# A change to a kernel

A Trainium2 kernel in raw Bass. Each change is traced through the code before it is run; then its result is given, and at the end why.

## The inputs

From the reference program:

~~~python
D_MODEL = 2048
BATCH = 1
SEQ = 256
DEPTH = 1
EPS = 1e-6
NSA_HEAD_DIM = 128
NSA_HEADS = D_MODEL // 256
NSA_KV_GROUPS = 2
NSA_HPG = NSA_HEADS // NSA_KV_GROUPS
NSA_WIDTH = NSA_HEADS * NSA_HEAD_DIM
NSA_KV_WIDTH = NSA_KV_GROUPS * NSA_HEAD_DIM
CMP_BLOCK = 32
CMP_STRIDE = 16
SLC_BLOCK = 64
SLC_TOPK = 16
WINDOW = 512
Q_BLOCK = 128
SEL_BIG = 1e6
RWKV_HEAD_DIM = 64
RWKV_HEADS = D_MODEL // 128
RWKV_WIDTH = RWKV_HEADS * RWKV_HEAD_DIM
W_RANK = 64
A_RANK = 64
G_RANK = 160
LNX_EPS = 64e-5
NSA_COLS = NSA_WIDTH + 6 * NSA_KV_WIDTH + 3 * NSA_HEADS
RWKV_COLS = 3 * RWKV_WIDTH + W_RANK + A_RANK + G_RANK
IN_COLS = NSA_COLS + RWKV_COLS
MIX_WIDTH = NSA_WIDTH + RWKV_WIDTH
MEM_TOKENS = 256
MEM_HEADS = 4
MEM_HEAD_DIM = D_MODEL // MEM_HEADS
N_GROUPS = 4
EXPERTS_PER_GROUP = 8
N_EXPERTS = N_GROUPS * EXPERTS_PER_GROUP
TOP_K_INNER = 2
EXPERT_FF = 256
kernel_name = "hymba_nsa_rwkv7_hiermoe_layer"
~~~

The reference program's inputs, by name, type and shape:

~~~text
x: float32 [1, 256, 2048]
mem: float32 [1, 256, 2048]
ln1_g: float32 [1, 2048]
w_in: float32 [1, 2048, 5944]
cmp_pos_k: float32 [1, 32, 128]
cmp_w1_k: float32 [1, 4096, 128]
cmp_w2_k: float32 [1, 128, 128]
cmp_pos_v: float32 [1, 32, 128]
cmp_w1_v: float32 [1, 4096, 128]
cmp_w2_v: float32 [1, 128, 128]
nsa_norm_g: float32 [1, 1024]
rwkv_mu: float32 [1, 3360]
rwkv_w0: float32 [1, 1024]
rwkv_w_up: float32 [1, 64, 1024]
rwkv_a0: float32 [1, 1024]
rwkv_a_up: float32 [1, 64, 1024]
rwkv_g_up: float32 [1, 160, 1024]
rwkv_k_k: float32 [1, 1024]
rwkv_k_a: float32 [1, 1024]
rwkv_r_k: float32 [1, 16, 64]
rwkv_lnx_g: float32 [1, 1024]
rwkv_lnx_b: float32 [1, 1024]
w_out: float32 [1, 2048, 2048]
ln_mem_g: float32 [1, 2048]
ln2_g: float32 [1, 2048]
wq_mem: float32 [1, 2048, 2048]
wk_mem: float32 [1, 2048, 2048]
wv_mem: float32 [1, 2048, 2048]
wo_mem: float32 [1, 2048, 2048]
ln3_g: float32 [1, 2048]
router_group_w: float32 [1, 2048, 4]
router_group_b: float32 [1, 4]
router_expert_w: float32 [1, 2048, 32]
router_expert_b: float32 [1, 32]
moe_w_gate: float32 [1, 32, 2048, 256]
moe_w_up: float32 [1, 32, 2048, 256]
moe_w_down: float32 [1, 32, 256, 2048]
lnf_g: float32 [2048]
~~~

## The kernel

This version passes the check below. Parts that the changes do not touch are left out, as marked.

~~~python
from contextlib import ExitStack
import concourse.bass as bass
from concourse import mybir
F32 = mybir.dt.float32
F32R = mybir.dt.float32r
I32 = mybir.dt.int32
ALU = mybir.AluOpType
ACT = mybir.ActivationFunctionType
AX = mybir.AxisListType
P = 128
T, D = 256, 2048
NT = T // P
NC = D // P
EPS = 1e-6
HD = 128
NH, NG = 8, 2
# ... lines 17 to 23 left out
SIDES = (tuple(zip(HEADS, HEADS)), tuple(zip(HEADS, HEADS[::-1])))
# ... lines 25 to 39 left out
class Progress:
    def __init__(self, sem, steps):
        self.sem, self.steps, self.n = sem, list(steps), 0
        self.value = {k: i + 1 for i, k in enumerate(self.steps)}
        assert len(self.value) == len(self.steps)
    def at(self, key):
        return self.sem, self.value[key]
    def mark(self, key):
        assert self.steps[self.n] == key, (self.steps[self.n], key)
        self.n += 1
        return self.sem, 1
def decoder_layer(nc, x_in, mem, ln1_g, w_in, cmp_pos_k, cmp_w1_k, cmp_w2_k, cmp_pos_v, cmp_w1_v,
# ... lines 52 to 56 left out
    with ctx:
        def sem(name):
            return ctx.enter_context(nc.semaphore(name))
# ... lines 60 to 64 left out
        def over(name, at, *dims, dtype=F32R):
            return nc.alloc_sbuf_tensor_at(name, [P, *dims], dtype, offset=arena_base + 4 * at)
# ... lines 67 to 87 left out
        hT_at = fixed.at
        hT = fixed.take(NC, T)
        concat_at = fixed.at
# ... lines 91 to 104 left out
        x_slot = over("tokens", start, NT, D, dtype=F32)
        r1 = Region(start, ARENA)
        qT = r1.take(NH, T)
        kvc = r1.take(4, T)
# ... lines 109 to 128 left out
        first_square_junk = over("first_square_junk", -(-r1.at // 8) * 8, NT, D, dtype=mybir.dt.bfloat16)
# ... lines 130 to 143 left out
        HI = 47744
        assert r1.at <= HI
        piece_at = [2 * UN, 2 * UN + 2 * PW, 3 * UN, 3 * UN + 2 * PW, HI + 8 * T, HI - 2 * PW - 384]
        blk = over("compress_blocks", piece_at[-1], 2, CMP, 32, dtype=F32)
        r1.at = piece_at[4] + 2 * PW
# ... lines 149 to 151 left out
        zer = over("zeros", r1.at, P)[:, :]
        r1.take(P)
        diag_at = r1.at
        dg = over("norm_diagonals", diag_at, NT, P, dtype=F32)
# ... lines 156 to 158 left out
        kmT = r2.take(NC, T)
        vm = r2.take(NT, D)
        keep2 = r2.at
        biasw = r2.take(2, T)
        hc = r2.take(2, 32)
        hc2 = r2.take(2, 32)
        hc3 = r2.take(2, 32)
        w2 = r2.take(2, P)
        kcmp = r2.take(32)
        vcmp = r2.take(2, P)
        sm_at = r2.at
        sm = r2.take(2, 2 * T + 16)
        pr = r2.take(2, 2 * T + 16)
        pT = r2.take(2, 5, P)
        ya = r2.take(NT, NH * HD)
        w1_home = (kmT.rearrange("p c t -> p (c t)"), over("compress_v_weights", sm_at, UN, dtype=F32)[:, :])
        assert sm_at + UN <= r2.at
        mxs = r2.take(2, 4)
        sums = r2.take(2, 4)
        coef = r2.take(2, 4)
# ... lines 179 to 184 stand in the diff
        rwkv_hi = over("rwkv_outputs_hi", start, NC // 2, T)
        square_junk = over("square_junk", start + NC // 2 * T, NT, D, dtype=mybir.dt.bfloat16)
        assert start + NC * T <= nsa_end
        x = r3.take(NT, D)
        x_end = r3.at
        mp = r3.take(2, 2, T)
        mpT = r3.take(2, 2, T)
        mst = r3.take(2, 2, 8)
        query_factor, query_minus = r3.take(2), r3.take(2)
        oT = concatT
        qmT = over("memory_queries", start, NC, T, dtype=F32)
        HU = UN // 2
        entries_end = start + NC * 2 * T
        assert entries_end + NT * 2 * T <= keep2 - UN
        units_at = (keep2 - UN, 0, UN, 2 * UN, 3 * UN, concat_at, ARENA - UN, hT_at)
        expert_unit = [over(f"expert_unit{i}", at, UN, dtype=F32)[:, :] for i, at in enumerate(units_at)]
        h3 = over("h3_by_chunk", start, NC, 2, NT, P)
        hs = over("entries_by_expert", start, NC, 2 * T, dtype=F32)
        r5 = Region(x_end, ARENA - UN)
        lnp, rb = r5.take(NC), r5.take(36)
        hs_pair = over("pair_entries", -(-r5.at // 8) * 8, NC, P, dtype=F32)
# ... lines 206 to 211 left out
        r5.at = -(-r5.at // 8) * 8
        def take_over(name, *dims):
            v = over(name, r5.at, *dims)
            r5.take(*dims)
            return v
        late_square_junk = over("late_square_junk", entries_end, 2, NT, 512, dtype=mybir.dt.bfloat16)
# ... lines 218 to 220 left out
        tTs = over("hidden_turned", entries_end + 2 * NT * P, 2, 2, P, dtype=F32)
        G = over("slot_onehots", r5.at, NT, 4 * CAP, dtype=F32)
        r5.take(NT, 4 * CAP)
        Gt = over("scatter_onehots", entries_end, 2, NT, P)
        G_all = over("entry_onehots", entries_end, NT, 2 * T)
# ... lines 226 to 243 left out
        lspl = [over(f"loop_split{i}", at, 2, HU) for i, at in
                enumerate((2 * UN, 3 * UN, ARENA - 2 * UN, ARENA - UN))]
        over_hT, over_concat = over("act_over_hT", hT_at, NC, T), over("act_over_concat", concat_at, NC, T)
        lnf = expert_unit[unit_of(NPAIR - 1, 0, 0) % NSLOT][:, 0:D]
        final_junk = over("final_square_junk", units_at[unit_of(NPAIR - 1, 0, 0) % NSLOT] + D, 8, 512,
# ... lines 249 to 275 left out
        bank = [banks[:, i, :] for i in range(8)]
# ... lines 277 to 293 left out
        nsa_order = [[("q", 0)], [("q", 1)], [], [("kc", 0), ("vc", 0), ("q", 2), ("q", 3), ("ks", 0), ("kw", 0),
                                                  ("vs", 0), ("vw", 0)]]
        nsa_col = {("q", i): 256 * i for i in range(4)}
        nsa_col.update({("kc", 0): 1024, ("vc", 0): 1280, ("ks", 0): 1536, ("vs", 0): 1792,
                        ("kw", 0): 2048, ("vw", 0): 2304})
        FIRST = len(units)
        for g in range(NGRP):
            if g + 1 < NGRP:
                rkv(g + 1)
            for key in nsa_order[g]:
                units.append((key, win, nsa_col[key]))
        NW = len(units)
        wkm = wk_mem[0].rearrange("(c p) n -> p c n", p=P)
        wvm = wv_mem[0].rearrange("(c p) n -> p c n", p=P)
        mem_units = [("mk", i) for i in range(8)] + [("mv", i) for i in range(8)]
        for w, i in mem_units:
            units.append(((w, i), wkm if w == "mk" else wvm, i * UC))
        NU = len(units)
        PIECES = 4 * NU
        WPIECES = 4 * NW
        MPIECES = PIECES - WPIECES
        keys = [k for k, _, _ in units]
        index = {k: n for n, k in enumerate(keys)}
# ... lines 317 to 321 left out
        piece_hi, piece_lo, piece_read = sem("piece_hi"), sem("piece_lo"), sem("piece_read")
        s_first = sem("first_unit_low_chunks_loaded")
        s_prm, s_ln1 = sem("params_loaded"), sem("first_gain_loaded")
        s_up = sem("up_loaded")
        s_gates = sem("gate_weights_loaded")
        s_mem = [sem(f"mem_tile{tt}_loaded") for tt in range(NT)]
        s_w2 = sem("w2_loaded")
        s_x = sem("x_loaded")
        x_tile = [sem(f"x_tile{tt}_loaded") for tt in range(NT)]
        s_w1 = [sem(f"compress_weights{i}_loaded") for i in range(2)]
        s_late = sem("late_params_loaded")
        s_out = sem("out_stored")
        dve_self, act_self, pool_self = sem("dve_self"), sem("act_self"), sem("pool_self")
        class Chain:
            def __init__(self, eng, s):
                self.eng, self.s, self.n = eng, s, 0
            def __call__(self, ins):
                self.n += 1
# ... lines 340 to 346 stand in the diff
        act_c = Progress(sem("act_params"), ["tm"])
        LV = range(1, 6)
        FLIPPED = ((0, 1), (0, 2), (1, 2), (0, 1), (0, 1))
        def away(lv, c):
            return sum(c in chunks for chunks in FLIPPED[:lv - 1]) % 2
        def inverse_at(lv, c, pi):
            return 4 * (pi ^ away(lv, c)) + c if lv else 2 * c + pi
        def turned_inverse_at(lv, c, pi):
            if lv == 0:
                return 2 * c + pi
            same = c in FLIPPED[lv - 1]
            return 4 * same + 2 * sum((d in FLIPPED[lv - 1]) == same for d in range(c)) + pi
        def level_banks(lv):
            return [2 + 2 * ((lv - 1 + i) % 3) for i in range(3)]
        TURNED = (lambda g: ("trb", g, 0), lambda g: ("trb", g, 1), lambda g: ("trv", g), lambda g: ("Z0", g))
        pe_rw = Progress(sem("pe_rwkv"), [
# ... lines 363 to 369 left out
        act_rw = Progress(sem("act_rwkv"), [
# ... lines 371 to 374 left out
        dve_rw = Progress(sem("dve_rwkv"), [
# ... lines 376 to 382 left out
        pool_rw = Progress(sem("pool_rwkv"), [
# ... lines 384 to 390 left out
        act_n = Progress(sem("act_norm"), [k for n in NORMS + ("nf",) for k in ([("n1", q, tt) for tt in range(NT) for q in ("sq", "sqrt")]
                                               if n == "n1" else ([] if n in SUMMED else [(n, "sq")]) + [(n, "sqrt")])])
        dve_n = Progress(sem("dve_norm"), [k for n in NORMS for k in
# ... lines 394 to 400 left out
        act_h1 = Progress(sem("tokens_hi"), range(8))
        act_mh = Progress(sem("mem_hi"), range(8))
        dve_ml = Progress(sem("mem_lo"), range(8))
        pe_n = Progress(sem("pe_norm"), [(n, f) for n in NORMS for f in range(fills[n])])
        HT = [(h, tt) for h in range(NH) for tt in range(NT)]
        NHT = len(HT)
        pe_a = Progress(sem("pe_nsa"), ["h", "sum", "kv"] + [
# ... lines 408 to 410 left out
        dve_a = Progress(sem("dve_nsa"), ["cube", "gelu", "kcmp"] + [
            k for i in range(NHT) for k in (("m", i), ("p", i))])
        act_a = Progress(sem("act_nsa"), ["hcw", "hc", "th"] + [
# ... lines 414 to 416 left out
        pool_a = Progress(sem("pool_nsa"), ["blk"])
# ... lines 418 to 425 left out
        def loop_source(wv_, n, i, s):
            if n == 1:
                return wv_[:, :, bass.ds((2 * i + s) * UC, UC)]
            k = NC // 2 * (s ^ (n == 0))
            return wv_[:, k:k + NC // 2, bass.ds((2 * i) * UC, WC)]
# ... lines 431 to 434 left out
        pe_m = Progress(sem("pe_mem"), [k for w, h in MEM_ORDER
                                        for k in ([(w, h, 0), (w, h, 1)] if w == "s" else [(w, h)])])
        dve_m = Progress(sem("dve_mem"), [k for h in range(MH) for k in
                                          [("m", h, 0), ("m", h, 1), ("p", h, 0), ("p", h, 1)]])
        act_m = Progress(sem("act_mem"), [k for w, h in MEM_ORDER
# ... lines 440 to 446 left out
        pe_r = Progress(sem("pe_router"), ["flat", "logits", "pos", "cnt"])
        dve_r = Progress(sem("dve_router"), ["flat", "h3lo", "goh", "chosen", "routed", "gd", "all0", "all", "base", "posm", "m2", "ovi", "weights"])
        act_r = Progress(sem("act_router"), [("h3hi", i) for i in range(NLU // 2)] + ["flat", "ge", "e2"])
# ... lines 450 to 474 left out
        def part(f):
# ... lines 476 to 479 left out
        GAPS.append(32 * NW - sum(GAPS))
        def raw_unit(n):
            if keys[n] == "misc2":
                return slot(n % 2)[:, 0:NC * 56].rearrange("p (c n) -> p c n", n=56)
            return unit_kc(n % 2)
        def raw_piece(p):
            n, i = divmod(p, 4)
            if keys[n] == "misc2" or keys[n][0] in TOKMAJOR:
                return raw_unit(n)[:, 4 * i:4 * i + 4, :]
            return raw_unit(n)[:, 8 * (i % 2):8 * (i % 2) + 8, i // 2 * P:i // 2 * P + P]
        def piece_buffer(p):
            m = p - WPIECES
            if m < NPW:
                return pieces[p % NPW]
            return pieces[NPW if m % NPB == NPW else (WPIECES + m % NPB) % NPW]
        def piece_earlier(p):
            return p - (NPW if p < WPIECES + NPW else NPB)
        def piece_turn(p):
            return {1: 1, 3: 2}[p] if p < 4 else p - 1
        def read_turn(p):
            return {1: 3, 2: 2}.get(p, p + 1)
        def piece_half(p, part):
            n = p // 4
            if keys[n] == "misc2":
                return piece_buffer(p)[:, part, 0:4 * 56].rearrange("p (c n) -> p c n", n=56)
            return piece_buffer(p)[:, part, :].rearrange("p (c n) -> p c n", n=UC if keys[n][0] in TOKMAJOR else P)
# ... lines 506 to 517 left out
        def h3_part(part, tt, i):
            return h3[:, :, part, tt, P // PAIRS * i:P // PAIRS * (i + 1)]
# ... lines 520 to 527 left out
        def _(sp):
            def load(n):
                key, src, c0 = units[n]
                if n >= 2:
                    sp.wait_ge(piece_lo, 4 * (n - 2) + 2)
                    if n == 2:
                        sp.wait_ge(*pool_c.at(("first", 2)))
                if key == "misc2":
# ... lines 536 to 544 left out
            for half, landed in enumerate((s_first, raw_full[0])):
# ... lines 546 to 572 left out
            for n in range(2, NW):
# ... lines 574 to 579 left out
            load(NW)
            for i, (w) in enumerate((cmp_w1_k, cmp_w1_v)):
                sp.dma_start(w1_home[i].rearrange("p (l f) -> p l f", l=CMP),
                             w[0].rearrange("(l d) f -> d l f", d=HD)).then_inc(s_w1[i], 16)
            for i, w in enumerate((cmp_w2_k, cmp_w2_v)):
                sp.dma_start(w2[:, i, :], w[0]).then_inc(s_w2, 16)
            for n in range(NW + 1, NU):
                load(n)
            def load_unit(expert, kind, i, full):
                if kind < 2:
                    for gu, src in enumerate((moe_w_gate, moe_w_up)):
                        w = src[0, bass.ds(expert, 1)].rearrange("e (p c) n -> p (e c) n", p=P)
                        sp.dma_start(gate_up_unit(i)[:, gu], w[:, kind * (NC // 2):kind * (NC // 2) + NC // 2, :])\
                            .then_inc(full, 16)
                else:
                    w = moe_w_down[0, bass.ds(expert, 1)].rearrange("e (c p) n -> p (e c) n", p=P)
# ... lines 596 to 600 left out
            for n, (_, w) in enumerate(LOOPS):
                wv_ = w.rearrange("(c p) n -> p c n", p=P)
                if n == 0:
                    for s in range(2):
                        sp.wait_ge(piece_lo, 4 * (NU - 2 + s) + 2)
# ... lines 606 to 700 left out
            with sp.If(nov > 0):
                with sp.Fori(0, ROUNDS - 1) as r:
                    with sp.Fori(0, NPAIR) as j:
                        v = r * NPAIR + j
                        sp.wait_ge(over_done, v + 1)
                        for kind in range(3):
                            for e in range(2):
                                load_unit(j * 2 + e, kind, 2 * kind + e + 1, over_full)
            for f in range(8):
                tt, q = divmod(f, 4)
                cs = slice(q * (D // 4), q * (D // 4) + D // 4)
                sp.wait_ge(*dve_n.at(("nf", "out", f)))
                sp.dma_start(out[0, tt * P:tt * P + P, cs], x[:, tt, cs]).then_inc(s_out, 16)
            sp.wait_ge(s_out, 128)
        @block.tensor
        def _(pe):
# ... lines 717 to 732 stand in the diff
                if key == "misc2":
                    c = 4 * (r // 8) + r % 8
                    if r % 8 >= 4:
                        return
                    for t, (x_, w_) in enumerate(PASSES):
                        mm = pe.matmul(b[0:56, 0:T], w(w_)[:, c % 4, :], hidden_x(x_, c),
                                       start=c + t == 0, stop=c == NC - 1 and t == 2)
                    if r % 8 == 3:
                        mm.then_inc(piece_read, 1)
                    return
                if key[0] in TOKMAJOR:
                    if r == 0:
                        pe.matmul(b2(n % 2, 4), zer, bc(zer.unsqueeze(1), 4, P), start=True, stop=False)
                    half = k % 8 // 4
                    c = 4 * (p % 4) + k % 4
                    for x_, w_ in PASSES:
                        mm = pe.matmul(b[:, half * UC:half * UC + UC], hidden_x(x_, c)[:, half * P:half * P + P],
                                       w(w_)[:, k % 4, :], start=False, stop=r == 2 * NC - 1 and x_ == 1)
                else:
                    half, c = divmod(r, NC)
                    for t, (x_, w_) in enumerate(PASSES):
                        mm = pe.matmul(b[:, half * T:half * T + T], w(w_)[:, k % 8, :], hidden_x(x_, c),
                                       start=c + t == 0 and n > 0, stop=c == NC - 1 and t == 2 and n + half > 0)
                if k % 8 == 7:
                    mm.then_inc(piece_read, 1)
            def pieces_of(p):
                return lambda part: piece_half(p, part)
            filling = Filling(GAPS, 0, 32 * NW)
# ... lines 761 to 763 left out
            def norm_transpose(name, f, src, by, free, place=part):
# ... lines 765 to 773 left out
            def token_transpose(name, f, added, free):
                tt, c4 = part(f)
                pe.wait_ge(out_loop, added + f + 3)
# ... lines 777 to 790 left out
            def first_products(c0, passes):
                for c in range(c0, c0 + 4):
                    for x_, w_ in passes:
                        mm = pe.matmul(bank[0][:, 0:T], piece_half(0, w_)[:, c, :], hidden_x(x_, c), start=False, stop=False)
# ... lines 795 to 800 left out
            first_products(0, PASSES[0:2])
            first_transpose(6)
            pe.wait_ge(*act_h1.at(3))
            first_products(4, PASSES[0:2])
            first_transpose(7)
            first_products(0, PASSES[2:])
            first_products(4, PASSES[2:]).then_inc(piece_read, 1)
# ... lines 808 to 816 left out
            for n in range(FIRST):
                if n:
                    gap()
                if n == FIRST - 2:
                    pe.wait_ge(*act_proj.at("misc2"))
# ... lines 822 to 838 left out
            for g in range(NGRP):
# ... lines 840 to 885 left out
                def turned(lv, b):
                    for n in range(4):
                        for pi in range(2):
                            for r, o in SIDES[pi]:
                                if lv < 3:
                                    l, rr = BK[r, n % 2, pi, chunk(2 * lv - 2 + n // 2)], ident[r, r]
                                elif lv == 3:
# ... lines 893 to 897 left out
                for lv in LV:
# ... lines 899 to 905 left out
                    for c in range(NCH):
                        for pi in range(2):
                            e, s = divmod(inverse_at(lv, c, pi), 4)
# ... lines 909 to 920 left out
                    if lv < 5:
                        for c in range(NCH):
                            for pi in range(2):
                                e, s = divmod(inverse_at(lv, c, pi), 4)
# ... lines 925 to 931 left out
                    for c_pair in zip(*flipped_last):
                        for pi in range(2):
                            for c in c_pair:
                                e, s = divmod(turned_inverse_at(lv, c, pi), 4)
# ... lines 936 to 941 left out
                for c in range(NCH):
                    tt, c2 = divmod(c, 2)
# ... lines 944 to 1027 left out
            for f in range(8):
                norm_transpose("nm", f, vm, None, lambda i: dve_ml.at(i))
# ... lines 1030 to 1038 left out
            filling2 = Filling(GAPS2, 8 * WPIECES, 8 * PIECES)
# ... lines 1040 to 1051 left out
            def nsa_scores(i):
# ... lines 1053 to 1059 left out
                lhs = qT[:, h, tt * P:tt * P + P]
# ... lines 1061 to 1089 left out
                                  start=n == 0, stop=False)
                        n += 1
                pe.matmul(o, t_[:, 4, :], vcmp[:, h // 4, :], start=False, stop=True)\
                  .then_inc(*pe_a.mark(("o", i)))
            for i in range(NHT + 2):
                if i < NHT:
                    nsa_scores(i)
                    gap2()
                if 0 < i <= NHT:
                    nsa_transposes(i - 1)
                    gap2()
                if i > 1:
                    nsa_values(i - 2)
                    gap2()
            gap2()
            pe.wait_ge(*dve_n.at(("na", "scaled")))
# ... lines 1106 to 1111 stand in the diff
                    pe.wait_ge(out_loop, n * NLU + max(2, 2 * q))
                    for s in range(2):
                        for h in range(2):
                            pe.wait_ge(loop_lo, 4 * q + 2 * (NLU * n + s) + h + 1)
                            pe.wait_ge(src_lo, src_ready[s])
                            for half in range(2):
                                b = bank[2 * (q % 2) + half][:, :]
                                for c in range(NC // 4):
                                    cc = NC // 2 * (s ^ turn) + NC // 4 * h + c
                                    for k, (x_, y_) in enumerate(PASSES):
                                        end = s + h == 2 and c == NC // 4 - 1 and k == 2
                                        mm = pe.matmul(b, src(x_, cc)[:, half * P:half * P + P],
                                                       lspl[2 * s + h][:, y_, c * WC:c * WC + WC],
                                                       start=s + h + c + k == 0, stop=end)
                                if s + h == 2 and half == 0:
                                    mm.then_inc(pe_first, 1)
                        mm.then_inc(pe_loop, 1)
            def turned_part(h, half, c0, passes, first=False, last=False):
                for c in range(c0, c0 + NC // 4):
                    for k, (x_, y_) in enumerate(passes):
                        at = c * UC + half * P
                        mm = pe.matmul(bank[half][:, 0:UC], lspl[h][:, y_, at:at + P], normed(x_, NC // 2 * h + c),
                                       start=first and c + k == 0, stop=last and c == NC // 2 - 1 and k == 2)
                return mm
            def looped_first(n, moved):
# ... lines 1137 to 1141 left out
                turned_part(0, 0, 0, PASSES[0:2], first=True)
                moved(5)
                turned_part(0, 1, 0, PASSES[0:2], first=True)
                for half in range(2):
                    turned_part(0, half, 0, PASSES[2:])
                moved(6)
                pe.wait_ge(src_hi, SRC_N2 + 4)
                for half in range(2):
                    turned_part(0, half, 4, PASSES[0:2])
                moved(7)
                for half in range(2):
                    turned_part(0, half, 4, PASSES[2:])
                pe.wait_ge(loop_lo, 2 * NLU * n + 2)
                for c0 in (0, 4):
                    pe.wait_ge(src_lo, SRC_N2 + (6 if c0 == 0 else 8))
                    for half in range(2):
                        mm = turned_part(1, half, c0, PASSES, last=c0 == 4)
                mm.then_inc(pe_loop, 1)
            def looped_turned(n, src, src_ready):
                for s in range(1, 2):
                    pe.wait_ge(out_loop, n * NLU + s + 1)
                    for h in range(2):
                        pe.wait_ge(loop_lo, 2 * (NLU * n + s) + h + 1)
                        for half in range(2):
                            for c in range(NC // 2):
                                for k, (x_, y_) in enumerate(PASSES):
                                    at = c * UC + half * P
                                    mm = pe.matmul(bank[2 * s + half][:, 0:UC], lspl[2 * s + h][:, y_, at:at + P],
                                                   src(x_, NC // 2 * h + c),
                                                   start=h + c + k == 0, stop=h == 1 and c == NC // 2 - 1 and k == 2)
                    mm.then_inc(pe_loop, 1)
                with pe.Fori(1, NLU // 2) as i:
                    for s in range(2):
                        pe.wait_ge(out_loop, n * NLU + s + 1 + 2 * i)
                        for h in range(2):
                            pe.wait_ge(loop_lo, 4 * i + 2 * (NLU * n + s) + h + 1)
                            pe.wait_ge(src_lo, src_ready[h])
                            for half in range(2):
                                b = bank[2 * s + half][:, 0:UC]
                                for c in range(NC // 2):
                                    for k, (x_, y_) in enumerate(PASSES):
                                        at = c * UC + half * P
                                        mm = pe.matmul(b, lspl[2 * s + h][:, y_, at:at + P], src(x_, NC // 2 * h + c),
                                                       start=h + c + k == 0, stop=h == 1 and c == NC // 2 - 1 and k == 2)
                        mm.then_inc(pe_loop, 1)
            def mixed(x_, c):
                if x_:
                    return over_concat[:, c, :]
                return over_hT[:, c, :] if c < NC // 2 else rwkv_hi[:, c - NC // 2, :]
            def normed(x_, c):
                return (over_concat, over_hT)[x_][:, c, :]
# ... lines 1193 to 1195 left out
            def memory_scores(h):
                if h == 0:
                    pe.wait_ge(out_loop, 2 + 2 * NLU)
                for tt in range(NT):
                    if h >= 2:
                        pe.wait_ge(*act_m.at(("e", h - 2, tt)))
                    for j in range(4):
                        mm = pe.matmul(score_bank(h, tt)[:, 0:T], qmT[:, 4 * h + j, tt * P:tt * P + P],
                                       kmT[:, 4 * h + j, :], start=j == 0, stop=j == 3)
# ... lines 1205 to 1214 left out
            def memory_values(h):
# ... lines 1216 to 1219 left out
                elif h >= 2:
# ... lines 1221 to 1227 left out
            for what, h in MEM_ORDER:
                if what == "s":
                    memory_scores(h)
                elif what == "t":
# ... lines 1232 to 1271 left out
            def gather(c, tiles=range(NT)):
                if c >= 4:
                    pe.wait_ge(act_hs if c % 2 else dve_hs, (c - 4) // 2 + 1)
                for tt in tiles:
                    for part in range(2):
                        mm = pe.matmul(bank[gather_bank(c)][:, :], h3[:, c, part, tt, :], G_all[:, tt, :],
                                       start=tt + part == 0, stop=tt + part == 2)
# ... lines 1279 to 1287 left out
            def pair_slots(p):
# ... lines 1289 to 1294 left out
                elif p:
# ... lines 1296 to 1303 left out
            def gate_up(p, q):
# ... lines 1305 to 1313 left out
                elif p == 1:
                    pe.wait_ge(pool_pair, max(q, 1))
                elif q % 2 == 0:
# ... lines 1317 to 1321 left out
                elif (p, q) in ((0, 0), (1, 0), (0, 2)):
# ... lines 1323 to 1346 left out
            def late_down(p, q):
# ... lines 1348 to 1351 left out
                elif q == 0:
# ... lines 1353 to 1369 left out
            def scatter(p, q):
                for f in (2 * q, 2 * q + 1):
# ... lines 1372 to 1375 left out
                    elif f < 2:
# ... lines 1377 to 1467 left out
        def _(act):
# ... lines 1469 to 1480 left out
            def copy_out(n):
                key = keys[n]
                act.wait_ge(piece_read, 4 * n + 4)
                i = n % 2
                if key == "misc":
                    ins = nc.scalar.copy(zraw[:, 0:2, 1:T + 1], b2(i))
                elif key == "misc2":
                    nc.scalar.copy(zraw[0:32, 3, 1:T + 1], bank[i][0:32, 0:T])
                    ins = A(gate_rows[32:56, :], bank[i][32:56, 0:T], ACT.Tanh, scale=0.5)
                elif key[0] == "rkv":
                    act.wait_ge(*(dve_rw.at(("mix", key[1] - 1)) if key[1] else dve_c.at("mixm")))
                    ins = nc.scalar.copy(zraw[:, 2 * key[2]:2 * key[2] + 2, 1:T + 1], b2(i))
                else:
                    j = key[1]
                    if key[0] in ("vs", "vw"):
                        dst = vsw[:, ("vs", "vw").index(key[0])]
# ... lines 1497 to 1503 stand in the diff
                ins.then_inc(*act_proj.mark(key))
            def ready(func, k):
                A(warmed[:, 2 * k:2 * k + 2], warm, func)
            act.wait_ge(*pool_c.at("warm"))
            ready(ACT.Sqrt, 0)
            for tt in range(NT):
                act.wait_ge(x_tile[tt], 16)
                A(first_square_junk[:, tt, :], x_slot[:, tt, :], ACT.Square, accum_out=rms_s[:, tt:tt + 1])\
                    .then_inc(*act_n.mark(("n1", "sq", tt)))
                act.wait_ge(*dve_n.at(("n1", "var", tt)))
                A(rms_s[:, tt:tt + 1], rms_r[:, tt:tt + 1], ACT.Sqrt).then_inc(*act_n.mark(("n1", "sqrt", tt)))
            act.wait_ge(*dve_c.at("ln1"))
            def normed_hi(name, f, gain, dst, place=part):
                tt, c4 = place(f)
                act.wait_ge(*pe_n.at((name, f)))
                for j in range(4):
                    c = 4 * c4 + j
                    ins = A(dst(c)[:, tt * P:tt * P + P], bank[4 + f % 4][:, j * P:j * P + P], ACT.Copy, scale=col(gain + c))
                return ins
            def chunk_hi(c):
                return hid_hi[c // 8][:, c % 8, :]
            def piece_rounded(p):
                n, i = divmod(p, 4)
                if i == 0 or p == 1:
                    act.wait_ge(raw_full[n % 2], 16 * (n // 2 + 1))
                    if keys[n] == "misc2":
                        act.wait_ge(s_gates, 16)
                if p == WPIECES + NPW:
                    act.wait_ge(*pe_a.at("h"))
                elif piece_earlier(p) >= 0:
                    act.wait_ge(piece_read, read_turn(piece_earlier(p)))
                nc.scalar.copy(piece_half(p, 0), raw_piece(p)).then_inc(piece_hi, 1)
            filling = Filling(GAPS, 0, 32 * NW)
            def gap():
                old, new = filling.step()
                for p in range(old // 8, new // 8):
                    if p + NPW < WPIECES + 4:
                        piece_rounded(p + NPW)
                    if p % 4 == 3:
                        copy_out(p // 4)
# ... lines 1544 to 1556 left out
            for g in range(NGRP):
# ... lines 1558 to 1578 left out
                for lv in LV:
                    if lv < 5:
                        _, x_bank, turned_bank_ = level_banks(lv)
                        act.wait_ge(*pe_rw.at(("X", g, lv, 0)))
                        nc.scalar.copy(X[:, 0].rearrange("p a b c -> p a (b c)"), banks[:, x_bank:x_bank + 2, 0:4 * CH])\
# ... lines 1584 to 1589 left out
                        nc.scalar.copy(dst, banks[:, turned_bank_:turned_bank_ + 2, 0:4 * CH]
# ... lines 1591 to 1594 left out
                for c in range(NCH):
                    if c:
                        act.wait_ge(*pe_rw.at(("Z", g, c)))
                        nc.scalar.copy(flat(Zs), bank[2][:, 0:2 * CH]).then_inc(*act_rw.mark(("Zs", g, c)))
# ... lines 1599 to 1603 left out
                nc.scalar.copy(tA, banks[:, 6:8, 0:T]).then_inc(*act_rw.mark(("ys", g)))
# ... lines 1605 to 1609 left out
                gap()
            for tt in range(NT):
                act.wait_ge(s_mem[tt], 16)
                ins = A(mem_square_junk, vm[:, tt, :], ACT.Square, accum_out=rms_s[:, tt:tt + 1])
                if tt == 0:
                    act_self_(ins)
            ins.then_inc(*act_n.mark(("nm", "sq")))
            root("nm")
            gap()
            gap()
            def mem_split(f0, f1):
                for f in range(f0, f1):
                    normed_hi("nm", f, c_lnm, chunk_hi).then_inc(*act_mh.mark(f))
            filling2 = Filling(GAPS2, 8 * WPIECES, 8 * PIECES)
            def gap2():
                old, new = filling2.step()
# ... lines 1626 to 1633 stand in the diff
                ins = nc.scalar.copy(hcw[:, i, :], bank[2 + i][:, 0:P])
            ins.then_inc(*act_a.mark("hcw"))
            mem_split(4, 8)
            act.wait_ge(*pe_a.at("sum"))
            nc.scalar.copy(flat(hc), bank[2][:, P:P + 64]).then_inc(*act_a.mark("hc"))
            act.wait_ge(*dve_a.at("cube"))
            A(hc3[:, :, 0:2 * NCMP], hc2[:, :, 0:2 * NCMP], ACT.Tanh, scale=0.7978845608028654)\
                .then_inc(*act_a.mark("th"))
            for p in range(WPIECES + 4, WPIECES + NPB):
                piece_rounded(p)
            gap2()
            gap2()
            def rwkv_outputs_hi(h):
                c = slice(NC // 4 * h, NC // 4 * h + NC // 4)
                return nc.scalar.copy(rwkv_hi[:, c, :], concatT[:, NC // 2 + NC // 4 * h:3 * NC // 4 + NC // 4 * h, :])
            SC = HD ** -0.5
            for i in range(NHT + 2):
# ... lines 1651 to 1666 left out
                if 0 < i <= NHT:
# ... lines 1668 to 1675 left out
                    nc.scalar.copy(flat(t_[:, 0:4]).rearrange("p (a b) -> p a b", a=2)[:, :, 0:nk], b2(5)[:, :, 0:nk])
                    nc.scalar.copy(t_[0:NCMP, 4, :], bank[6][0:NCMP, 0:P]).then_inc(*act_a.mark(("t", i - 1)))
# ... lines 1678 to 1680 left out
                if i > 1:
                    h, tt = HT[i - 2]
                    act.wait_ge(*pe_a.at(("o", i - 2)))
                    nc.scalar.copy(ya[:, tt, h * P:h * P + P], bank[7][:, 0:P]).then_inc(*act_a.mark(("o", i - 2)))
# ... lines 1685 to 1690 left out
            def loop_half(s, h):
                nc.scalar.copy(lspl[2 * s + h][:, 0, :], slot(s)[:, h * HU:h * HU + HU]).then_inc(loop_hi, 1)
# ... lines 1693 to 1696 left out
            def squares(i, n):
                for tt in range(NT):
# ... lines 1699 to 1701 left out
                    A(late_square_junk[:, i % 2, tt, :] if n else square_junk[:, tt, bass.ds(i * WC, WC)], x[:, tt, bass.ds(i * WC, WC)], ACT.Square,
                      accum_out=rms_p[:, tt, bass.ds(i, 1)]).then_inc(squared, 1)
            def loop_stream(n, out_copy=False, last=False, square_last=True):
                def step(i, s, weights):
                    if out_copy or weights:
                        act.wait_ge(pe_loop, 2 * i + n * NLU + s + 1)
                    if out_copy:
                        for half in range(2):
                            ins = nc.scalar.copy(qmT[:, bass.ds(4 * i + 2 * s + half, 1), :],
# ... lines 1711 to 1733 left out
            act.wait_ge(piece_read, PIECES - 2)
# ... lines 1735 to 1749 left out
            for what, h in MEM_ORDER:
# ... lines 1751 to 1757 left out
                elif what == "t":
# ... lines 1759 to 1761 left out
                    nc.scalar.copy(flat(mpT[:, h % 2]), turned_bank(h)[:, :]).then_inc(*act_m.mark(("t", h)))
                else:
                    act.wait_ge(*pe_m.at(("o", h)))
                    for j in range(2):
                        ins = nc.scalar.copy(over_concat[:, 4 * h + 2 * j:4 * h + 2 * j + 2, :], b2(output_banks(h)[j]))
# ... lines 1767 to 1779 left out
            nc.scalar.copy(lgT[0:36, :], bank[2][0:36, 0:T]).then_inc(*act_r.mark("flat"))
# ... lines 1781 to 1786 left out
            def gathered(q, first):
# ... lines 1788 to 1791 left out
                for e in range(2):
                    ins = nc.scalar.copy(hs_pair[:, o, e * CAP:e * CAP + CAP], hs[:, o, bass.ds(first[e], CAP)])
# ... lines 1794 to 1796 left out
            def hidden(b):
                return nc.scalar.copy(tTs[:, b, :, :], b2(b, 4)[:, 0:2, :])
            def down_hi(q):
                return nc.scalar.copy(osp[q % 2][:, 0, :], bank[4 + q][:, :])
            def pair_hidden(p):
                act.wait_ge(pe_trh, p + 1)
                hidden(p % 2).then_inc(act_tT, 1)
# ... lines 1804 to 1830 left out
            def square(f):
                q, tt = divmod(f, 2)
# ... lines 1833 to 1847 left out
            with act.If(nov > 0):
                A(warmed[:, 0:2], warm, ACT.Tanh)
                with act.Fori(0, ROUNDS - 1) as r:
                    with act.Fori(0, NPAIR) as j:
# ... lines 1852 to 1856 left out
                        hidden(0).then_inc(over_tT, 1)
# ... lines 1858 to 1871 left out
        def _(dve):
# ... lines 1873 to 1892 left out
            def normed_out(name, f, gcol):
                tt, c4 = part(f)
# ... lines 1895 to 1898 left out
            def normed_lo(f, gain, dst, hi, place=part):
# ... lines 1900 to 1917 left out
            def piece_rest(p):
                dve.wait_ge(piece_hi, piece_turn(p))
                V.tensor_tensor(piece_half(p, 1), raw_piece(p), piece_half(p, 0).bitcast(F32), ALU.subtract)\
                    .then_inc(piece_lo, 1)
            filling, passed, issued = Filling(GAPS, 0, 32 * NW), [0], [NPW]
            def gap(most=PIECES):
                ready = min(passed[0] + NPW, WPIECES + 4, issued[0] + most)
# ... lines 1925 to 1928 left out
            def chunk_hi(c):
                return hid_hi[c // 8][:, c % 8, :]
            for f in range(8):
                dve.wait_ge(*act_h1.at(f))
                normed_lo(f, c_ln1, lambda c: hid_lo[:, c, :], chunk_hi, by_half).then_inc(*dve_n.mark(("n1", "out", f)))
# ... lines 1934 to 1950 left out
            dve.wait_ge(*act_proj.at("misc2"))
# ... lines 1952 to 1962 left out
            for g in range(NGRP):
                def mix(j):
                    dve.wait_ge(*act_proj.at(("rkv", g, j)))
# ... lines 1966 to 2074 left out
                dve.wait_ge(*act_rw.at(("sq2", g)))
                link(V.reciprocal(small_v, small_v))
                V.tensor_copy(by_head(tC), bc(small_v.unsqueeze(2), 8, CH)).then_inc(*dve_rw.mark(("vn", g)))
                dve.wait_ge(*pe_rw.at(("vb", g)))
                link(V.tensor_tensor(tB, tB, b2(4), ALU.mult))
                for pi in range(2):
                    ins = V.tensor_scalar(tB[:, pi, :], tB[:, pi, :], col(c_lg + 2 * g + pi), col(c_lb + 2 * g + pi),
                                          ALU.mult, ALU.add)
                link(ins)
                link(V.tensor_tensor(tB, tB, tI, ALU.add))
                V.tensor_tensor(concatT[:, 8 + 2 * g:10 + 2 * g, :], tB, b2(5), ALU.mult)\
                    .then_inc(*dve_rw.mark(("out", g)))
                gap()
            gap()
            scaled_rows("nm", vm, D)
            gap()
            for p in range(issued[0], WPIECES + 4):
# ... lines 2092 to 2098 stand in the diff
                passed2[0] = filling2.step()[1] // 8
            for f in range(8):
                dve.wait_ge(*act_mh.at(f))
                normed_lo(f, c_lnm, lambda c: hid_lo[:, c, :], chunk_hi).then_inc(*dve_ml.mark(f))
            dve.wait_ge(*act_a.at("hc"))
            link(V.tensor_tensor(hc2v, hcv, hcv, ALU.mult))
            link(V.tensor_scalar(hc2v, hc2v, 0.044715, 1.0, ALU.mult, ALU.add))
            V.tensor_tensor(hc2v, hc2v, hcv, ALU.mult).then_inc(*dve_a.mark("cube"))
            dve.wait_ge(*act_a.at("th"))
            link(V.scalar_tensor_tensor(out=hcv, in0=hc3v, scalar=1.0, in1=hcv, op0=ALU.add, op1=ALU.mult))
            V.tensor_scalar(hcv, hcv, 0.5, None, ALU.mult).then_inc(*dve_a.mark("gelu"))
            dve.wait_ge(*pool_c.at("nsa"))
            dve.wait_ge(*pe_a.at("kv"))
            V.tensor_copy(kcmp[:, 0:2 * NCMP], bank[3][:, 0:2 * NCMP])
            V.tensor_copy(flat(vcmp)[0:NCMP], bank[3][0:NCMP, P:3 * P]).then_inc(*dve_a.mark("kcmp"))
            for p in range(WPIECES + 4, WPIECES + NPB):
                piece_rest(p)
# ... lines 2116 to 2180 left out
            def loop_stream(n, residual=True, last=False):
                def step(i, s, weights):
                    if residual and s == 1:
                        for tt in range(NT):
# ... lines 2185 to 2188 left out
                            xs = x[:, tt, bass.ds(i * WC, WC)]
# ... lines 2190 to 2299 left out
            for tt, key in enumerate(("all0", "all")):
                link(V.tensor_scalar(G_all[:, tt, :], iota_e, last_entry[:, tt:tt + 1], None, ALU.is_equal))
                V.scalar_tensor_tensor(out=G_all[:, tt, :], in0=iota_e, scalar=first_entry[:, tt:tt + 1],
                                       in1=G_all[:, tt, :].bitcast(F32), op0=ALU.is_equal, op1=ALU.add)\
                    .then_inc(*dve_r.mark(key))
# ... lines 2305 to 2353 left out
            def pair_copied(o, first):
                for e in range(2):
                    ins = V.tensor_copy(hs_pair[:, o, e * CAP:e * CAP + CAP], hs[:, o, bass.ds(first[e], CAP)])
# ... lines 2357 to 2363 left out
            def slots(turned, at, b, c0, into):
                V.tensor_copy(Gt[:, into, :, :], bank[turned][:, at:at + 2 * P].rearrange("p (a b) -> p a b", a=2))
                V.tensor_scalar(half_factor[:, into:into + 1], bank[b][:, c0:c0 + 1], 0.5, None, ALU.mult)
                for e in range(2):
                    o = slice(e * CAP, e * CAP + CAP)
                    ins = V.tensor_copy(slot_weight[o, into:into + 1], bank[b][o, c0 + 1 + e:c0 + 2 + e])
# ... lines 2370 to 2378 left out
            def hidden(p):
# ... lines 2380 to 2389 left out
            def added(b, f):
                xs = x[:, f % 2, f // 2 * 512:f // 2 * 512 + 512]
                return TT(xs, xs, bank[b][:, :], ALU.add)
            def add(p, f):
                dve.wait_ge(pe_sc, 8 * p + f + 1)
                added(scatter_bank(f) if p < NPAIR - 2 else last_bank(f), f).then_inc(dve_sc, 1)
# ... lines 2396 to 2416 left out
            hidden(0)
            hidden(1)
            outputs(0)
            for p in range(2, NPAIR):
# ... lines 2421 to 2423 left out
                hidden(p)
            nov = dve.value_load(count_i[0:1, 0:1], min_val=0, max_val=1)
            down(NPAIR - 2, 0)
            for p in (NPAIR - 2, NPAIR - 1):
                for q in range(4):
                    if q < 3:
                        down(p, q + 1)
                    elif p < NPAIR - 1:
# ... lines 2432 to 2434 left out
            with dve.If(nov > 0):
                dve.wait_ge(squared, SUMMED["nf"] - 4)
                V.tensor_copy(osum[:, 0:1], osum[:, 1:2]).then_inc(over_done, 1)
                with dve.Fori(0, ROUNDS - 1) as r:
# ... lines 2439 to 2448 left out
                    with dve.Fori(0, NPAIR) as j:
# ... lines 2450 to 2452 left out
                        V.tensor_copy(round_weights, comb[:, :, bass.ds(j, 1), :].rearrange("p t o c -> p t (o c)"))
                        V.tensor_copy(round_pos, posm[:, :, bass.ds(j * 2, 2)]).then_inc(over_g, 1)
# ... lines 2455 to 2459 left out
                        pair_copied(slice(0, NC), [dve.value_load(base_i[0:1, bass.ds(j * 2 + e, 1)], min_val=0,
# ... lines 2461 to 2468 left out
                        for q in range(4):
                            dve.wait_ge(over_hi, v * 4 + q + 1)
                            down_lo(q).then_inc(over_lo, 1)
                            for f in (2 * q, 2 * q + 1):
                                dve.wait_ge(over_sc, v * 8 + f + 1)
                                added(3 - f % 2, f).then_inc(over_add, 1)
# ... lines 2475 to 2478 left out
            for f in range(8):
                tt, q = divmod(f, 4)
# ... lines 2481 to 2485 left out
        def _(pool):
# ... lines 2487 to 2502 left out
            for k, B in enumerate((2, 4, 8, 16, 32, 64)):
# ... lines 2504 to 2510 left out
            for p in (0, 2):
                link(G_.tensor_copy(piece_half(p, 0), raw_piece(p)))
                G_.tensor_tensor(piece_half(p, 1), raw_piece(p), piece_half(p, 0).bitcast(F32), ALU.subtract)\
# ... lines 2514 to 2557 left out
            pool.wait_ge(*act_proj.at(("vc", 0)))
            for i in range(2):
                G_.memset(blk[:, i, :, 2 * NCMP:], 0.0)
                for n in range(NG):
                    kv = kvc[:, 2 * i + n, :].rearrange("p (m r) -> p m r", r=STRIDE)
# ... lines 2563 to 2598 left out
            def copied_pair(p):
                first = [pool.value_load(base_i[0:1, 2 * p + e:2 * p + e + 1], min_val=0, max_val=2 * T - CAP)
                         for e in range(2)]
                def copied(c0, c1):
                    for e in range(2):
                        ins = G_.tensor_copy(hs_pair[:, c0:c1, e * CAP:e * CAP + CAP], hs[:, c0:c1, bass.ds(first[e], CAP)])
# ... lines 2605 to 2636 left out
def kernel(**inputs):
# ... lines 2638 to 2647 left out
    for i, (shape, dtype) in enumerate(_OUTS):
# ... lines 2649 to 2652 left out
    got = tuple(r.results[0][f"out_{i}_dram"] for i in range(len(_OUTS)))
    return got[0]
~~~

## The check

Each version is built for the chip and then run in the instruction-level simulator with its race detector on. The run must end, and the outputs must be finite and agree with the reference within bounds. A version can fail by a data race, a semaphore race, a deadlock, NaN or inf, wrong values, a read of memory that it has not written, or a refusal by the build. The simulator fills memory that was never written with NaN and refuses most reads of bytes that still belong to an earlier tile. The race detector takes semaphore waits and drains, with what follows from them, as order. Queue order serves between TensorE's matmuls and transposes, except in the row-tile case below; on another engine it does not order a compute instruction's write after an earlier compute instruction's read, whatever the distance. It also counts as data races, when nothing orders them, two engines on one PSUM bank and 32-partition quadrant, reads included; two matmuls from different row tiles of one tiling mode into one bank and quadrant; and two Pool instructions in which different Q7 cores both read or both write the same 16 partitions, the cores being counted from each operand's start partition. A wait on an engine's compute instruction covers its earlier compute instructions. Most reads of SBUF or PSUM bytes last written under another tensor's name are refused, padding included.

## Change 1, to the kernel above

~~~diff
--- before.py
+++ after.py
@@ -179,6 +179,13 @@
         assert r2.at <= piece_at[-1]
         hid_hi = (over("hidden_hi_low_chunks", concat_at, 8, T), over("hidden_hi_high_chunks", HI, 8, T))
         hid_lo = over("hidden_lo_chunks", hT_at, NC, T)
+        both_low = over("hidden_lo_and_hi_low_chunks", hT_at, 2, NC, T)
+        apart = HI - hT_at - 8 * T
+        both_high = over("hidden_lo_and_hi_high_chunks", hT_at + 8 * T, apart + 8 * T)
+        def hidden_both(c):
+            if c < 8:
+                return both_low[:, :, c, :]
+            return bass.AP(both_high, (c - 8) * T, [(apart + 8 * T, P), (apart, 2), (1, T)])
         pieces = [over(f"piece{i}", at, 2, PW) for i, at in enumerate(piece_at)]
         mem_square_junk = over("mem_square_junk", sm_at + UN, D, dtype=mybir.dt.bfloat16)[:, :]
         r3 = Region(keep2, ARENA)
@@ -340,7 +347,8 @@
                 ins.then_inc(self.s, 1)
                 self.eng.wait_ge(self.s, self.n)
         TOKMAJOR = ("vs", "vw", "mv")
-        act_proj = Progress(sem("act_projection_copied"), keys)
+        act_proj = Progress(sem("act_projection_copied"), [k for k in keys if k[0] != "mk"])
+        mk_low, mk_copied = sem("mem_keys_low_sum_copied"), sem("mem_keys_half_copied")
         pool_c = Progress(sem("pool_constants"), ["warm", "clear", "ident", ("first", 0), ("first", 2), "masks", "nsa", "padded", "sums", "moe"])
         pe_c = Progress(sem("pe_params"), ["ln1", "prm", "gates"])
         dve_c = Progress(sem("dve_params"), ["ln1", "prm", "mixm", "gds", "gates"])
@@ -717,16 +725,47 @@
             PASSES = ((0, 0), (0, 1), (1, 0))
             def hidden_x(part, c):
                 return hid_lo[:, c] if part else hid_hi[c // 8][:, c % 8]
+            def key_product(n, i, r):
+                half, c = divmod(r, NC)
+                b, p = bank[half], 4 * n + r // 8
+                if c == 0:
+                    if i:
+                        pe.wait_ge(mk_copied, 2 * i - 1 + half)
+                    else:
+                        pe.wait_ge(*act_proj.at(keys[n - 2 + half]))
+                if i == 0 and r in (0, NC // 2):
+                    pe.wait_ge(*dve_ml.at(3 if r == 0 else 7))
+                if r % 8 == 0:
+                    pe.wait_ge(piece_lo, piece_turn(p))
+                w = lambda part: piece_half(p, part)[:, r % 8, :]
+                if i == 0 and half == 0:
+                    for t, (x_, w_) in enumerate(PASSES):
+                        mm = pe.matmul(b[:, 0:T], w(w_), hidden_x(x_, c), start=c + t == 0, stop=c == NC - 1 and t == 2)
+                    if r % 8 == 7:
+                        mm.then_inc(piece_read, 1)
+                    return
+                def with_both():
+                    return pe.matmul(b.rearrange("p (a b) -> p a b", a=2), w(0), hidden_both(c), start=c == 0, stop=c == NC - 1)
+                if c == 0:
+                    with_both()
+                mm = pe.matmul(b[:, 0:T], w(1), hid_hi[c // 8][:, c % 8], start=False, stop=c == NC - 1)
+                if c:
+                    mm = with_both()
+                if r % 8 == 7:
+                    mm.then_inc(piece_read, 1)
             def product(k):
                 n, r = divmod(k, 2 * NC)
                 key, p = keys[n], k // 8
                 b = bank[n % 2]
-                if r == 0 and n >= 2:
+                if key[0] == "mk":
+                    return key_product(n, key[1], r)
+                if key in (("mv", 0), ("mv", 1)):
+                    if r == 0:
+                        pe.wait_ge(mk_copied, 15 + key[1])
+                elif r == 0 and n >= 2:
                     pe.wait_ge(*act_proj.at(keys[n - 2]))
                 if n == 0 and r == NC // 2:
                     pe.wait_ge(*dve_n.at(("n1", "out", 7)))
-                if n == NW and r in (0, NC // 2):
-                    pe.wait_ge(*dve_ml.at(3 if r == 0 else 7))
                 if k % 8 == 0:
                     pe.wait_ge(*(pool_c.at(("first", p)) if p in (0, 2) else (piece_lo, piece_turn(p))))
                 w = pieces_of(p)
@@ -1106,6 +1145,7 @@
             for f in range(4):
                 norm_transpose("na", f, ya, None, None)
             pe.wait_ge(*act_proj.at(keys[-1]))
+            pe.wait_ge(mk_copied, 16)
             pe.nop().then_inc(out_loop, 2)
             def looped_tokens(n, src, src_ready, turn=0):
                 for q in range(PAIRS):
@@ -1497,7 +1537,7 @@
                     elif key[0] == "mv":
                         dst = vm[:, :, j * UC:j * UC + UC]
                     else:
-                        into, at = {"q": (qT, 2 * j), "kc": (kvc, 0), "vc": (kvc, 2), "mk": (kmT, 2 * j),
+                        into, at = {"q": (qT, 2 * j), "kc": (kvc, 0), "vc": (kvc, 2),
                                     "ks": (ksw, 0), "kw": (ksw, 2)}[key[0]]
                         dst = into[:, at:at + 2, :]
                     ins = nc.scalar.copy(dst, b2(i))
@@ -1626,8 +1666,14 @@
                 for p in range(old // 8, new // 8):
                     if p + NPB < PIECES:
                         piece_rounded(p + NPB)
-                    if p % 4 == 3:
-                        copy_out(p // 4)
+                    n, i = divmod(p, 4)
+                    if keys[n][0] == "mk":
+                        if i % 2:
+                            act.wait_ge(piece_read, p + 1)
+                            j = 2 * keys[n][1] + i // 2
+                            nc.scalar.copy(kmT[:, j, :], bank[i // 2][:, 0:T]).then_inc(mk_low if j else mk_copied, 1)
+                    elif i == 3:
+                        copy_out(n)
             mem_split(0, 4)
             act.wait_ge(*pe_a.at("h"))
             for i in range(2):
@@ -2092,7 +2138,19 @@
                 piece_rest(p)
             hcv, hc2v, hc3v = (t[:, :, 0:2 * NCMP] for t in (hc, hc2, hc3))
             filling2, passed2, issued2 = Filling(GAPS2, 8 * WPIECES, 8 * PIECES), [WPIECES], [WPIECES + NPB]
+            added = [WPIECES]
+            def keys_out(p):
+                n, i = divmod(p, 4)
+                j = 2 * keys[n][1] + i // 2
+                if j == 0:
+                    return
+                dve.wait_ge(mk_low, j)
+                V.tensor_tensor(kmT[:, j, :], kmT[:, j, :], bank[i // 2][:, T:2 * T], ALU.add).then_inc(mk_copied, 1)
             def gap2():
+                for p in range(added[0], passed2[0]):
+                    if p % 2 and keys[p // 4][0] == "mk":
+                        keys_out(p)
+                added[0] = passed2[0]
                 for p in range(issued2[0], min(passed2[0] + NPB, PIECES)):
                     piece_rest(p)
                 issued2[0] = max(issued2[0], passed2[0] + NPB)
~~~

### Trace

1. The diff, in order.
 - Four names are added: `both_low` at `hT_at`, [2, NC, T]; `apart`; `both_high` at `hT_at + 8 * T`, `apart + 8 * T` words per partition; and `hidden_both(c)`, a two-part view.
 - `act_proj` loses the "mk" keys; the semaphores `mk_low` and `mk_copied` are added.
 - PE gains `key_product` for the eight mk units (banks 0 and 1, one half per bank). The `product` waits for mk, mv 0 and mv 1 change, and the `dve_ml` wait moves.
 - PE adds `pe.wait_ge(mk_copied, 16)` before the `out_loop` nop.
 - ACT drops "mk" from `copy_out`. Its `gap2` copies columns 0:T of bank 0 or 1 to `kmT[:, j, :]`.
 - DVE `gap2` runs `keys_out`, which adds columns T:2T into `kmT`.

2. Arithmetic of the key product. In `both_low[:, :, c, :]`, part 0 starts at `hT_at`, which is `hid_lo`. Part 1 starts NC*T = 4096 words later. `hT = fixed.take(NC, T)` is followed directly by `concat_at = fixed.at`, so part 1 lies on the low chunks of `hid_hi` up to any rounding in `take`, whose lines are left out. Columns 0:T therefore receive w0·lo, T:2T receive w0·hi, and 0:T also receive w1·hi. Their sum is the three PASSES. For i = 0, half 0 the three passes all go to columns 0:T, and `keys_out` returns at j = 0. The values agree.

3. Start flags. At c = 0 `with_both()` goes first with start=True over all 512 columns, and w1·hi follows with start=False and accumulates. For c > 0 all have start=False. The output is 512 fp32, one bank, within the matmul limit. At c = 15 the first matmul carries stop and the second follows; the Trainium skill's PSUM page states that `last_mm` has no observable effect. Closed.

4. Address of the high chunks. `both_high` has row length `apart + 8 * T`, equal to the partition step (apart + 8T, P). For c = 8 the offset is 0: part 0 is `hT_at + 8T`, which is `hid_lo` chunk 8, and part 1 is `hT_at + 8T + apart` = HI, which is `hid_hi[1]` chunk 0. For c = 15 the offset is 7*T = 1792, and the last word read in part 1 is at apart + 2047, inside the row. The step of `apart` elements must stay below 32768, so `hT_at` must exceed 47744 - 2048 - 32768 = 12928. `piece_at` places pieces at 3*UN and 3*UN + 2*PW, likely below `hT_at`; UN is in left-out lines, and 3*UN with UN = NC*256 = 4096 is already 12288, with two pieces more above it. The step fits on that reading.

5. Bank reuse counts. `mk_copied` gets 1 from ACT at j = 0, then one per j from DVE. Unit i, half h waits for 2i - 1 + h: unit 1 half 0 waits 1 (j = 0), unit 1 half 1 waits 2 (j = 1), unit 7 half 1 waits 14 (j = 13). mv 0 waits 15 (j = 14) and mv 1 waits 16 (j = 15). Can DVE's increment for j = 1 overtake ACT's for j = 0? DVE waits `mk_low` >= 1, which ACT raises at j = 1, after j = 0 on its FIFO queue, so the values keep their meaning. The last wait is 16 = 1 + 15. Bank n % 2 for mv 0 needs NW even; the lines that add the first units, which help decide it, are left out.

6. Engines on one bank. ACT reads bank i//2 after `piece_read` >= p + 1, where p is the last piece of that half. DVE reads the same bank only after `mk_low` >= j, raised by that ACT copy, which also orders the `kmT` write before DVE's read. PE refills the bank only after `mk_copied`. No two engines meet in a bank on these lines.

7. Deadlock between gaps. `keys_out(p)` covers pieces up to `passed2[0]`, one gap behind. Could one PE gap both finish a half and need its bank again? The bank is needed again 16 products later, so only a gap longer than 16 products would hold this. There are 16 units * 32 = 512 products over about 48 gaps in the score loop plus several others, near 10 each. GAPS2 is left out, so this stays possible but not shown.

8. Who writes the bytes that `hidden_both` reads, and under which name? The high parts are written by ACT through `mem_split`: `normed_hi("nm", f, c_lnm, chunk_hi)` with `chunk_hi` returning `hid_hi[c // 8][:, c % 8, :]`, names "hidden_hi_low_chunks" and "hidden_hi_high_chunks". The low parts are written by DVE: `normed_lo(f, c_lnm, lambda c: hid_lo[:, c, :], chunk_hi)`, name "hidden_lo_chunks". No hunk changes these writers. No printed line writes through `both_low` or `both_high`; they occur only in `hidden_both`, read by PE.

9. Trip to the first such read. At n = NW, i = 0, half 0 the operands are `hidden_x`, the original names. At r = 16 (half 1, c = 0) PE passes `act_proj` of `keys[NW - 1]`, `dve_ml.at(7)` and `piece_lo`, then issues `with_both()`, whose moving operand is `both_low[:, :, 0, :]`. Those bytes were last written as "hidden_lo_chunks" and "hidden_hi_low_chunks". The check refuses most reads of bytes last written under another tensor's name. Does the equal address help? The rule goes by the name of the last write, not by the address, and no rewrite stands between. At c = 8, `bass.AP(both_high, ...)` meets the same refusal.

10. The order of the data is otherwise good: the waits on `dve_ml` cover the ACT halves through `act_mh`. So the objection is ownership of the bytes and not a race.

11. Weighing. The counts, banks and sums close. The gap-length deadlock is only possible and rests on left-out lines. The read through "hidden_lo_and_hi_low_chunks" occurs on every schedule, at the second half of the first memory-key unit, before any output. The forecast is a refused read of bytes still belonging to other tensors. The doubt left is whether the ownership check treats these overlaid names so strictly.

Verdict before the run: it reads memory that it has not written, or goes out of bounds (chance of passing: 22 in 100).

### Result

The version read memory that it had not written, or went out of bounds.

~~~text
RuntimeError: Attempt to read data for sbuf tensor hidden_lo_and_hi_low_chunks_58 (id: 18) accessed memory that's potentially conflicting with
  - hidden_hi_low_chunks_55 (line 66, 
~~~

## Trying a fix

Step 8 found it: the message's `hidden_lo_and_hi_low_chunks_58` is only read, while `hidden_hi_low_chunks_55`, the one conflicting name before the message is cut, is `chunk_hi`'s target. Step 9 extends this to `hidden_lo_chunks` and `both_high`. Writers and wide reads need one shared tensor.

~~~diff
--- before.py
+++ after.py
@@ -178,13 +178,13 @@
         coef = r2.take(2, 4)
         assert r2.at <= piece_at[-1]
-        hid_hi = (over("hidden_hi_low_chunks", concat_at, 8, T), over("hidden_hi_high_chunks", HI, 8, T))
-        hid_lo = over("hidden_lo_chunks", hT_at, NC, T)
-        both_low = over("hidden_lo_and_hi_low_chunks", hT_at, 2, NC, T)
-        apart = HI - hT_at - 8 * T
-        both_high = over("hidden_lo_and_hi_high_chunks", hT_at + 8 * T, apart + 8 * T)
+        hidden_row = HI + 8 * T - hT_at
+        hidden_parts = over("hidden_parts", hT_at, hidden_row)
+        def hidden_view(at, n):
+            return hidden_parts[:, at - hT_at:at - hT_at + n * T].rearrange("p (c t) -> p c t", t=T)
+        hid_hi = (hidden_view(concat_at, 8), hidden_view(HI, 8))
+        hid_lo = hidden_view(hT_at, NC)
         def hidden_both(c):
-            if c < 8:
-                return both_low[:, :, c, :]
-            return bass.AP(both_high, (c - 8) * T, [(apart + 8 * T, P), (apart, 2), (1, T)])
+            apart = concat_at - hT_at if c < 8 else HI - hT_at - 8 * T
+            return bass.AP(hidden_parts, c * T, [(hidden_row, P), (apart, 2), (1, T)])
         pieces = [over(f"piece{i}", at, 2, PW) for i, at in enumerate(piece_at)]
         mem_square_junk = over("mem_square_junk", sm_at + UN, D, dtype=mybir.dt.bfloat16)[:, :]
~~~

All printed writers and readers of `hid_hi` and `hid_lo` now go through `hidden_parts`, as does `hidden_both`, so names agree while addresses stay. The step for low chunks is now computed from `concat_at`. The new tensor spans other live tensors; this is safe if ownership follows the bytes accessed and not the bounding range. Left-out uses of the views and the gap deadlock of step 7, whose lengths are not printed, are the remaining risks. The repair is more likely than not to pass. Chance of passing: 66 in 100.

The patched version stopped with an error in the simulator.

~~~text
RuntimeError: I-5425: start=False matmul into banks outside an open accumulation group in that PSUM bank (none started, already stopped, or the data belongs to another group): missing start=True?
~~~

### A second try, on top of the first

The run shows the ownership refusal no longer stops the version; another fault that it hid now shows. The message names a start=False matmul outside an open group but no line, so the place is recounted. In `key_product` the wide product at c == 0 opens a group over all 512 columns. At c == NC - 1 the `w(1)` product on columns 0:T is issued first and carries `stop=c == NC - 1`; `with_both()` follows in the same bank with start=False. Its columns 0:T then add into a group already stopped. Step 3 saw this order and closed it by the chip's indifference to `last_mm`, but the simulator follows the flag. The repair must leave the stop to the last matmul alone, which is always `with_both()` when c is NC - 1. Other printed groups here stop on their last product.

~~~diff
--- before.py
+++ after.py
@@ -749,5 +749,5 @@
                 if c == 0:
                     with_both()
-                mm = pe.matmul(b[:, 0:T], w(1), hid_hi[c // 8][:, c % 8], start=False, stop=c == NC - 1)
+                mm = pe.matmul(b[:, 0:T], w(1), hid_hi[c // 8][:, c % 8], start=False, stop=False)
                 if c:
                     mm = with_both()
~~~

Each wide half now has one start, at c == 0, and one stop, on the wide product at c == 15 that ends it; sums and semaphore counts are unchanged. The new risk in the flags is small. Still open are the gap lengths of step 7, since `keys_out` runs one gap late, and the strided read across `hidden_parts` if it is judged by its whole range. These leave passing likely but not certain. Chance of passing: 74 in 100.

The patched version passed the check.

The pass confirms that the stop flag was the second fault and that the strided read across `hidden_parts` is accepted; no gap deadlock occurred. The patched version was not run on a chip. The two-part product stays and nothing is given up. Products and waits are as before, and so are addresses unless `take` rounds, which left-out lines decide. So the patch only makes the names and the group flag legal for the check; it quiets the check, and no printed line shows a fault that a chip would meet. The new stop flag was run only together with the shared tensor.

## Why change 1 failed

Two rules decide the case. The first is the check's own: most reads of SBUF or PSUM are refused where the bytes were last written under another tensor's name. Before the change, PE read these bytes through `hid_lo` and `hid_hi`, the names under which DVE and ACT wrote them.

The second is the simulator's: in this kernel a start=False matmul needs an open accumulation group in its bank, and stop=True closes that group, on part of its columns too. Before the change, each key half ended on its one stopping product.

Only the checker objects, as far as the printed lines go. The Trainium skill's SBUF page describes an operand as a start address with steps and counts, which carries no name, and its PSUM page gives `last_mm` no observable effect. For chunks 8 to 15 the address arithmetic is exact; for 0 to 7 the failing version needs `concat_at` = `hT_at` + 4096, which holds unless `take` rounds (left out). A chip was not run.

The trace in hindsight. The forecast was right, and for the right cause: steps 8 and 9 decided it. Step 3's "Closed" was wrong for this check: the early stop on the w1·hi product was a second fault, hidden by the first, since the simulator follows the flag. Step 9 is false in one detail: "At r = 16 (half 1, c = 0) PE passes ... `dve_ml.at(7)`". The condition is `r in (0, NC // 2)`, so that wait stands at r = 8, in half 0; the order it gives still holds at r = 16. Step 4 guessed the place of `hT_at`; the patched version keeps the same step `HI - hT_at - 8 * T` for the high chunks, and the build accepts it. The gap deadlock left open in step 7 and the even `NW` in step 5 rested on left-out lines; the patched version keeps those waits and ends in the simulator.

To carry over. When a change adds a second named overlay so that one operand can span two existing buffers, check under which name the bytes were last written; under this check an equal address does not make the read legal. Check as well that only the last matmul of an accumulation group carries stop, even where the chip ignores the flag.
